# A change to a kernel

A Trainium2 kernel in Tile. Each change is traced through the code before it is run; then its result is given, and at the end why.

## The inputs

From the reference program:

~~~python
D_MODEL = 1024
BATCH = 1
SEQ = 512
DEPTH = 2
GROUP_WIDTH = D_MODEL // 4
MIX_WIDTH = 4 * GROUP_WIDTH
FOX_HEADS = 4
FOX_HEAD_DIM = GROUP_WIDTH // FOX_HEADS
Q_BLOCK = 128
GLA_HEADS = 4
GLA_DV = GROUP_WIDTH // GLA_HEADS
GLA_DK = GLA_DV // 2
GLA_GATE_RANK = 16
GLA_GATE_TAU = 16.0
GLA_CHUNK = 64
MLA_HEADS = 4
MLA_NOPE_DIM = 64
MLA_ROPE_DIM = 32
MLA_V_DIM = GROUP_WIDTH // MLA_HEADS
MLA_Q_LORA = 256
MLA_KV_LORA = 128
ROPE_THETA = 10000.0
SSM_D_INNER = GROUP_WIDTH
SSM_HEAD_DIM = 64
SSM_HEADS = SSM_D_INNER // SSM_HEAD_DIM
SSM_GROUPS = 2
SSM_STATE = 128
SSM_CONV = 4
SSM_CHUNK = 128
SSM_CONV_DIM = SSM_D_INNER + 2 * SSM_GROUPS * SSM_STATE
FFN_HIDDEN = -(-8 * D_MODEL // (3 * 256)) * 256
EPS = 1e-6
IN_COLS = sum(IN_SPLITS)
kernel_name = "hybrid_fox_gla_mla_ssd_block"
~~~

The reference program's inputs, by name, type and shape:

~~~text
x: float32 [1, 512, 1024]
positions: int32 [1, 512]
norm1: float32 [2, 1024]
w_in: float32 [2, 1024, 3000]
fox_f_bias: float32 [2, 4]
gla_gate_w2: float32 [2, 16, 128]
gla_gate_b: float32 [2, 128]
gla_out_norm: float32 [2, 64]
mla_q_norm: float32 [2, 256]
mla_w_uq: float32 [2, 256, 384]
mla_kv_norm: float32 [2, 128]
mla_w_ukv: float32 [2, 128, 512]
ssm_conv_w: float32 [2, 4, 768]
ssm_conv_b: float32 [2, 768]
ssm_dt_bias: float32 [2, 4]
ssm_A_log: float32 [2, 4]
ssm_D: float32 [2, 4]
ssm_norm: float32 [2, 256]
w_out: float32 [2, 1024, 1024]
norm2: float32 [2, 1024]
w_gate: float32 [2, 1024, 2816]
w_up: float32 [2, 1024, 2816]
w_down: float32 [2, 2816, 1024]
final_norm: float32 [1024]
~~~

## The kernel

This version passes the check below. Parts that the changes do not touch are left out, as marked.

~~~python
import numpy as np
import concourse.bass as bass
import concourse.tile as tile
from concourse import mybir
AF = mybir.ActivationFunctionType
ALU = mybir.AluOpType
F32 = mybir.dt.float32
F32R = mybir.dt.float32r
I32 = mybir.dt.int32
PSUM = bass.MemoryType.PSUM
P = 128
T = 512
NB = T // P
D = 1024
KC = D // P
HID = 2816
HC = HID // P
EPS = 1e-6
FQ, FK, FV, FF = 0, 256, 512, 768
GQ, GK, GV, GR, GG = 772, 900, 1028, 1284, 1540
MCQ, MCKV, MKR = 1556, 1812, 1940
SZ, SXBC, SDT = 1972, 2228, 2996
NEG = -1.0e30
TAU = 16.0
AHEAD = 2
RAWS, PARTS = 2, 3
LOOKAHEAD = 2
RATE_F, RATE_M, RATE_S, RATE_G = 2, 2, 1, 2
WARM = 11
ROPE_AT = 3
SECOND_HALF = 4
PAD = 72
FIRST = """N0 A0 P00 N1 A1 P10 P01 P11 N2 P02 P12 B0 N3 P03 P13 B1 N4 P04 P14 N5 P05 P15 N6 P06 P16 N7 P07 P17 W2 Q0 Q1 Q2 Q3
Q4 Q5 Q6 Q7"""
ORDERED = {mybir.EngineType.PE, mybir.EngineType.DVE, mybir.EngineType.Activation}
FRONT_COLS = (GR, GR + 128, SZ, SZ + 128) + tuple(SXBC + 128 * j for j in range(6))
RINGS = dict(a=8, b=8, c=8, l=8, rg=2, m=2, gv=2, fv=2, as_=4, at=4, g=6, f=6)
ACT_SET = "natural_log_exp_and_others"
HID_PARTS = ((0, 8), (8, 15), (15, 22))
def _rope_inv():
    return np.float32(10000.0) ** (-(np.arange(16, dtype=np.float32) / np.float32(16.0)))
def _unit(w):
    k = w.shape[0] // P
    return w.reshape(k, P, -1).transpose(1, 0, 2).reshape(P, -1)
def _weights(I, depth=2):
    units, shapes = [], []
    def add(*ws):
        u = np.concatenate([_unit(w) for w in ws], 1)
        shapes.append((u.shape[1] // ws[0].shape[1], ws[0].shape[1]))
        units.append(np.pad(u, ((0, 0), (0, 1024 - u.shape[1]))))
    for l in range(depth):
# ... lines 52 to 55 left out
        small = np.zeros((D, P), np.float32)
        for dst, src, n in ((0, FF, 4), (4, SDT, 4), (32, GG, 16), (64, MKR, 32), (96, MKR + 16, 16), (112, MKR, 16)):
            small[:, dst:dst + n] = win[:, src:src + n]
        add(small)
        for c0 in FRONT_COLS[2:] + (FK, FQ):
# ... lines 61 to 81 left out
def _columns(I):
    rows = [np.asarray(I[n]).reshape(-1, P) for n in ("norm1", "norm2", "ssm_conv_w", "ssm_conv_b", "gla_gate_b",
                                                     "mla_q_norm", "mla_kv_norm", "ssm_norm", "final_norm")]
    rows.append(np.tile(I["gla_out_norm"], (1, 2)))
    bc = np.stack([I[n] for n in ("fox_f_bias", "ssm_dt_bias", "ssm_A_log", "ssm_D")], 1).reshape(1, 32)
    d = np.repeat(np.asarray(I["ssm_D"]).reshape(4, 2), 64, 1).T
    c = np.arange(P) % 32
    rope = np.stack([_rope_inv()[c % 16], np.where(c < 16, -1.0, 1.0)], 1)
    return np.ascontiguousarray(np.concatenate([np.concatenate(rows).T, np.tile(bc, (P, 1)), d, rope], 1), np.float32)
def _pieces():
    full = 6.283185307179586476925286766559
    rest, out = full, []
    for bits in (8, 8, 8, 24):
        m, e = np.frexp(rest)
        q = np.floor(m * 2.0 ** bits) / 2.0 ** bits * 2.0 ** e
        out.append(float(np.float32(q)))
        rest = rest - out[-1]
    return out
def trunk(tc, I, out, shapes, depth=2):
    nc = tc.nc
    PE, V, S, G = nc.tensor, nc.vector, nc.scalar, nc.gpsimd
    def blk(i, n=P):
        return slice(i * n, (i + 1) * n)
    from contextlib import ExitStack
    with ExitStack() as es:
        pool = lambda name, bufs=1, **k: es.enter_context(tc.tile_pool(name=name, bufs=bufs, **k))
        cp = pool("const")
        xp = pool("resid")
        ap = pool("act", bufs=8)
        wp = pool("weights", bufs=3)
        sp = pool("small", bufs=1)
        mp = pool("mix", bufs=1)
        sp.tile([P, PAD], F32, tag="pad", name="pad")
# ... lines 115 to 117 left out
        def ps_proj(name):
            return pj.tile([P, T], F32, tag="pj", name=name)
        def ps_mix(name):
            return pm.tile([P, T], F32, tag="pm", name=name)
        def ps_acc(name):
            return pa.tile([P, T], F32, tag="pa", name=name)
        def tmp(tag, name, cols=T, dt=F32, parts=P):
            return mp.tile([parts, cols], dt, tag=tag, bufs=RINGS[tag], name=name)
        xT = [xp.tile([P, T], F32, name=f"xT{k}") for k in range(KC)]
        def load_x(k):
            nc.sync.dma_start(xT[k], I["x"][k])
        pcv = cp.tile([P, 176], F32, name="pcv")
        nc.scalar.dma_start(pcv[:, :152], I["columns"])
        col = lambda i: pcv[:, i:i + 1]
        bc = pcv[:, 114:146].rearrange("p (l c) -> p l c", l=2)
        dcol = pcv[:, 146:150].rearrange("p (l c) -> p l c", l=2)
        rc = pcv[:, 150:152]
        ones = cp.tile([P, P], F32, name="ones")
        V.memset(ones, 1.0)
        onec = ones[:, 0:1]
        ident = cp.tile([P, P], F32, name="ident")
        G.affine_select(ident, ones, pattern=[[-1, P]], compare_op=ALU.is_equal, fill=0.0, base=0,
                        channel_multiplier=1)
        pps = ps_mix("pps")
        for _ in range(WARM):
            PE.matmul(pps[:, P:2 * P], lhsT=ones, rhs=ones, start=True, stop=True)
        S.preload_act_table_set(ACT_SET)
        tri = cp.tile([P, P], F32, name="tri")
        G.affine_select(tri, ones, pattern=[[1, P]], compare_op=ALU.is_ge, fill=0.0, base=0,
                        channel_multiplier=-1)
        zeros = tmp("f", "zeros", P)
        V.memset(zeros, 0.0)
        maskT = cp.tile([P, P], F32, name="maskT")
        G.affine_select(maskT, zeros, pattern=[[1, P]], compare_op=ALU.is_ge, fill=NEG, base=0,
                        channel_multiplier=-1)
        maskA = cp.tile([P, T], F32, name="maskA")
        V.memset(maskA, 0.0)
        G.affine_select(maskA[:, 384:512], zeros, pattern=[[-1, P]], compare_op=ALU.is_ge, fill=-NEG, base=0,
                        channel_multiplier=1)
        ones_h = cp.tile([P, P], F32, name="ones_h")
        V.memset(ones_h, 0.0)
        V.memset(ones_h[0:64, 0:64], 1.0)
        V.memset(ones_h[64:128, 64:128], 1.0)
        gmask = cp.tile([P, 64], I32, name="gmask")
        sel = cp.tile([72, 4, P], F32R, name="sel")
        def selectors():
            for half in range(2):
                V.tensor_copy(gmask[blk(half, 64)], tri[blk(half, 64), blk(half, 64)])
            for h in range(4):
                V.tensor_tensor(sel[:, h, :], ident[0:72, 4 + h:5 + h].broadcast_to((72, P)),
                                ident[0:72, 68 + h:69 + h].broadcast_to((72, P)), op=ALU.add)
        gsgn = cp.tile([P, 8], F32, name="gsgn")
        gbias = cp.tile([P, 2, 8], F32, name="gbias")
        gfac = cp.tile([P, 2, 8], F32, name="gfac")
        def gate_constants():
            V.memset(gsgn[:, 0:4], -1.0)
            V.memset(gsgn[:, 4:8], 1.0)
            V.tensor_tensor(gbias, bc[:, :, 0:8], gsgn.unsqueeze(1).broadcast_to((P, 2, 8)), op=ALU.mult)
            V.memset(gfac, -1.0)
            S.activation(gfac[:, :, 4:8], bc[:, :, 8:12], AF.Exp)
            V.tensor_scalar(gfac[:, :, 4:8], gfac[:, :, 4:8], -1.0, None, op0=ALU.mult)
        cs = cp.tile([P, T], F32, name="cs")
        def rope_angles():
            ang, kk, ab = tmp("g", "ang"), tmp("g", "kk"), tmp("g", "ab")
            posi = tmp("g", "posi", T, I32)
            nc.scalar.dma_start(posi, I["positions"].broadcast_to((P, T)))
            V.tensor_copy(ang, posi)
            V.tensor_scalar(ang, ang, rc[:, 0:1], None, op0=ALU.mult)
# ... lines 186 to 192 left out
            V.tensor_scalar(ab, ab, -1.0, float(np.pi / 2), op0=ALU.mult, op1=ALU.add)
            V.memset(cs[0:64], 1.0)
            return ang, ab
        def rope_tables(ang, ab):
            S.activation(cs[64:96], ab[64:96], AF.Sin)
            last = S.activation(cs[96:128], ang[96:128], AF.Sin)
            V.tensor_scalar(cs[96:128], cs[96:128], rc[96:128, 1:2], None, op0=ALU.mult)
            return last
        class Weights:
            def __init__(self):
                self.loaded, self.ready, self.n = [], [], 0
            def load(self, parts=1):
                i, (nk, ncol) = self.n, shapes[self.n]
                self.n += 1
                raw = wp.tile([P, 1024], F32, tag="wr", bufs=RAWS, name=f"wr{i}")
                self.loaded.append((raw, i, nk, ncol))
                for c in (blk(j, nk * ncol // parts) for j in range(parts)):
                    nc.sync.dma_start(raw[:, c], I["weights"][i][:, c])
                    yield
            def split(self, pieces=1):
                if not self.loaded:
                    list(self.load())
                raw, i, nk, ncol = self.loaded.pop(0)
                n = nk * ncol
                h, lo = (wp.tile([P, 1024], F32R, tag=f"w{c}", bufs=PARTS, name=f"w{c}{i}") for c in "hl")
                for c in (blk(j, n // pieces) for j in range(pieces)):
                    S.copy(h[:, c], raw[:, c])
                    V.tensor_tensor(lo[:, c], raw[:, c], h.bitcast(F32)[:, c], op=ALU.subtract)
                    yield h, lo
                self.ready.append(tuple(t[:, :n].rearrange("p (k c) -> p k c", k=nk) for t in (h, lo)))
            def prefetch(self, n):
                while (self.n < len(shapes) or self.loaded) and len(self.ready) < n:
                    for _ in self.split():
                        pass
            def get(self):
                self.prefetch(AHEAD + 1)
                return self.ready.pop(0)
        W = Weights()
        def prod(ps, w, act, c0=0, ks=None, t=slice(0, T), nk=None):
            wh, wl = w
            n = len(act) if ks is None else nk or KC
            for k in range(n) if ks is None else ks:
                ah, al = (a[:, t] for a in act[k])
                PE.matmul(ps, lhsT=wh[:, k, c0:c0 + P], rhs=ah, start=k == 0, stop=False)
                PE.matmul(ps, lhsT=wl[:, k, c0:c0 + P], rhs=ah, start=False, stop=False)
                last = PE.matmul(ps, lhsT=wh[:, k, c0:c0 + P], rhs=al, start=False, stop=k == n - 1)
            return last
        def prod_tok(ps, parts, b):
            n = len(parts)
            for k, ((ah, al), wh, wl) in enumerate(parts):
                PE.matmul(ps, lhsT=ah[:, blk(b)], rhs=wh, start=k == 0, stop=False)
                PE.matmul(ps, lhsT=ah[:, blk(b)], rhs=wl, start=False, stop=False)
                PE.matmul(ps, lhsT=al[:, blk(b)], rhs=wh, start=False, stop=k == n - 1)
        def rsqrt(ps, n, tag, name, r=None):
            v, t = tmp(tag, f"{name}v"), tmp(tag, f"{name}t")
            r = tmp(tag, f"{name}r") if r is None else r
            V.tensor_scalar(v, ps, 1.0 / n, EPS, op0=ALU.mult, op1=ALU.add)
            S.activation(t, v, AF.Ln)
            S.activation(r, t, AF.Exp, scale=-0.5)
            S.activation(t, r, AF.Square)
            V.scalar_tensor_tensor(v, t, -0.5, v, op0=ALU.mult, op1=ALU.mult)
            V.scalar_tensor_tensor(r, v, 1.5, r, op0=ALU.add, op1=ALU.mult)
            return r
        def rsqrt_col(src, name, n=NB):
            v, t = (sp.tile([P, n], F32, tag=f"rc{i}", name=f"{name}{i}") for i in "vt")
            r = sp.tile([P, n], F32, tag="rcr", bufs=2, name=f"{name}c")
            V.tensor_scalar(v, src, 1.0 / D, EPS, op0=ALU.mult, op1=ALU.add)
            S.activation(t, v, AF.Ln)
            S.activation(r, t, AF.Exp, scale=-0.5)
            V.tensor_tensor(t, r, r, op=ALU.mult)
            V.scalar_tensor_tensor(v, t, -0.5, v, op0=ALU.mult, op1=ALU.mult)
            V.scalar_tensor_tensor(r, v, 1.5, r, op0=ALU.add, op1=ALU.mult)
            return r
        class Norm:
            def __init__(self, g0, name):
                self.g0, self.name, self.act, self.acc = g0, name, [], None
            def chunk(self, k, src=None):
                name, g = self.name, col(self.g0 + k)
                src = xT[k] if src is None else src
                ah = ap.tile([P, T], F32R, tag="ah", name=f"{name}h{k}")
                al = ap.tile([P, T], F32R, tag="al", name=f"{name}l{k}")
                high = S.activation(ah, src, AF.Copy, scale=g)
                low = V.scalar_tensor_tensor(al, src, g, ah.bitcast(F32), op0=ALU.mult, op1=ALU.subtract)
                self.act.append((ah, al))
                self.last = high, low
            def square(self, k, adds=None):
                if k == 0:
                    self.acc = tmp("g", f"{self.name}acc")
                    S.activation(self.acc, xT[k], AF.Square)
                else:
                    sq = tmp("f", f"{self.name}q{k}")
                    square = S.activation(sq, xT[k], AF.Square)
                    (adds or (V if k == KC - 1 else G)).tensor_tensor(self.acc, self.acc, sq, op=ALU.add)
                    return square
            def columns(self):
                self.ps = ps_mix(f"{self.name}ms")
                for b in range(NB):
                    PE.matmul(self.ps[:, b:b + 1], lhsT=self.acc[:, blk(b)], rhs=onec, start=True, stop=True)
                self.col = rsqrt_col(self.ps[:, 0:4], self.name)
            def spread(self):
                dg = tmp("f", f"{self.name}dg")
                V.tensor_tensor(dg.rearrange("p (b t) -> p b t", b=NB), ident.unsqueeze(1).broadcast_to((P, NB, P)),
                                self.col.unsqueeze(2).broadcast_to((P, NB, P)), op=ALU.mult)
                ps = ps_mix(f"{self.name}sp")
                PE.matmul(ps, lhsT=ones, rhs=dg, start=True, stop=True)
                r = sp.tile([P, T], F32, tag="rn", name=f"{self.name}r")
                S.copy(r, ps)
                return r
            def first_two(self, pa_, pb_, split=KC - 1, with_col=True):
                wa, wb = W.get(), W.get()
                for ks in (range(split), range(split, KC)):
                    for ps, w in ((pa_, wa), (pb_, wb)):
                        last = prod(ps, w, self.act, ks=ks)
                if self.acc is None:
                    high, low = self.last
                    with tc.issue_after(high.ins), tc.issue_after(low.ins):
                        for k in range(KC):
                            self.square(k, V)
                with tc.issue_after(last.ins):
                    if with_col:
                        self.columns()
                        return self.spread()
                    ps = ps_mix(f"{self.name}ms")
                    PE.matmul(ps, lhsT=ones, rhs=self.acc, start=True, stop=True)
                    return rsqrt(ps, D, "f", self.name, sp.tile([P, T], F32, tag="rn", name=f"{self.name}r"))
        def mix_tile(name):
            return tmp("m", f"{name}mix")
        def mix_operand(src, name):
            h = ap.tile([P, T], F32R, tag="ah", name=f"{name}mh")
            lo = ap.tile([P, T], F32R, tag="al", name=f"{name}ml")
            S.copy(h, src)
            V.tensor_tensor(lo, src, h.bitcast(F32), op=ALU.subtract)
            return h, lo
        def joint_gates(l, sm, res):
            ps = ps_mix(f"jg{l}")
            for b in range(NB):
                PE.transpose(ps[:, 8 * b:8 * b + 8], sm[0:8, blk(b)], ident[0:8, 0:8])
            j = lambda nm: sp.tile([P, 4, 8], F32, tag=f"j{nm}", name=f"j{nm}{l}")
            f2 = lambda t: t.rearrange("p b c -> p (b c)")
            bcast = lambda t: t.unsqueeze(1).broadcast_to((P, 4, 8))
            y, e, s, s2, p, spl, a, csum, tot = (j(n) for n in ("y", "e", "s", "q", "p", "sp", "a", "cs", "tot"))
            V.tensor_tensor(y, ps[:, 0:32].rearrange("p (b c) -> p b c", b=4), bcast(gsgn), op=ALU.mult)
            V.tensor_tensor(y, y, bcast(gbias[:, l, :]), op=ALU.add)
            V.scalar_tensor_tensor(e, y, -1.0, y, op0=ALU.mult, op1=ALU.max)
            S.activation(e, e, AF.Exp, scale=-1.0)
            V.tensor_scalar(s, e, 2.0, None, op0=ALU.add)
            V.reciprocal(s, s)
            V.tensor_tensor(s, e, s, op=ALU.mult)
            V.tensor_tensor(s2, s, s, op=ALU.mult)
            V.tensor_scalar(p, s2, 2.0 / 17, None, op0=ALU.mult)
            for k in range(7, 0, -1):
                V.scalar_tensor_tensor(p, p, 2.0 / (2 * k + 1), s2, op0=ALU.add, op1=ALU.mult)
            V.scalar_tensor_tensor(p, p, 2.0, s, op0=ALU.add, op1=ALU.mult)
            V.scalar_tensor_tensor(spl, y, 0.0, p, op0=ALU.max, op1=ALU.add)
            V.tensor_tensor(a, spl, bcast(gfac[:, l, :]), op=ALU.mult)
            yield
            pc_ = ps_mix(f"jc{l}")
            PE.matmul(pc_[:, 0:32], lhsT=tri, rhs=f2(a), start=True, stop=True)
            PE.matmul(pc_[:, 32:64], lhsT=ones, rhs=f2(a), start=True, stop=True)
            V.tensor_copy(f2(csum), pc_[:, 0:32])
            V.tensor_copy(f2(tot), pc_[:, 32:64])
            pre = sp.tile([P, 3, 4], F32, tag="jpre", name=f"jpre{l}")
            V.tensor_copy(pre[:, 0, :], tot[:, 0, 0:4])
            for b in (1, 2):
                V.tensor_tensor(pre[:, b, :], pre[:, b - 1, :], tot[:, b, 0:4], op=ALU.add)
            V.tensor_tensor(csum[:, 1:4, 0:4], csum[:, 1:4, 0:4], pre, op=ALU.add)
            yield
            pr = ps_mix(f"jr{l}")
            for b in range(NB):
                PE.transpose(pr[0:8, blk(b)], csum[:, b, :], ident)
            rows = sm[0:8]
            S.copy(rows, pr[0:8, :])
            rr = sp.tile([72, T], F32R, tag="jrr", name=f"jrr{l}")
            G.memset(rr.bitcast(F32), 0.0)
            V.tensor_copy(rr[0:8], rows)
            V.tensor_tensor(rr[64:72], rows, rr.bitcast(F32)[0:8], op=ALU.subtract)
            ncs = sp.tile([P, 4, 4], F32, tag="jn", name=f"jn{l}")
            V.tensor_scalar(ncs, csum[:, :, 4:8], -1.0, None, op0=ALU.mult)
            dec = sp.tile([P, 4, 4], F32, tag="jd", name=f"jd{l}")
            V.tensor_tensor(dec, ncs, tot[:, :, 4:8], op=ALU.add)
            res.update(rr=rr, spl=spl, ncs=ncs, dec=dec, tot=tot)
        def ssm(l, fr, g_, res):
            rr, spl, ncs, dec, tot = (g_[n] for n in ("rr", "spl", "ncs", "dec", "tot"))
            z, xs, Bm, Cm = fr[0:2], fr[2:4], fr[4:6], fr[6:8]
            S.activation(dec, dec, AF.Exp)
            V.tensor_tensor(dec, dec, spl[:, :, 4:8], op=ALU.mult)
            etot = sp.tile([P, 4, 4], F32, tag="jet", name=f"jet{l}")
            S.activation(etot, tot[:, :, 4:8], AF.Exp)
            lt = lambda nm: tmp("l", f"{nm}{l}")
            xdt, xdc, bt, st = ([lt(f"{nm}{i}") for i in range(2)] for nm in ("xdt", "xdc", "bt", "st"))
            for b0 in (0, 2):
                ps = ps_mix(f"xt{l}_{b0}")
                for b in (b0, b0 + 1):
                    for c in range(2):
                        PE.transpose(ps[:, blk(2 * (b - b0) + c)], xs[c][:, blk(b)], ident)
                v4 = lambda t: t.rearrange("p (b h d) -> p b h d", b=2, h=4)
                bc4 = lambda t: t.unsqueeze(3).broadcast_to((P, 2, 4, 64))
# ... lines 390 to 392 left out
            for g in range(2):
                ps = ps_mix(f"bt{l}_{g}")
                for b in range(3):
                    PE.transpose(ps[:, blk(b)], Bm[g][:, blk(b)], ident)
                S.copy(bt[g][:, 0:384], ps[:, 0:384])
            yield
            sv = [st[0][:, 0:256], st[0][:, 256:512], st[1][:, 0:256]]
            for b in range(3):
                ps = ps_mix(f"st{l}_{b}")
                for g in range(2):
                    PE.matmul(ps[:, blk(g)], lhsT=bt[g][:, blk(b)], rhs=xdc[b // 2][:, blk(2 * (b % 2) + g)], start=True,
                              stop=True)
                if b == 0:
                    V.tensor_copy(sv[0], ps[:, 0:256])
                else:
                    for h in range(4):
                        V.scalar_tensor_tensor(sv[b][:, blk(h, 64)], sv[b - 1][:, blk(h, 64)], etot[:, b, h:h + 1],
                                               ps[:, blk(h, 64)], op0=ALU.mult, op1=ALU.add)
            yield
            for g in range(2):
                sc = ps_mix(f"sc{l}_{g}")
                for b in range(NB):
                    PE.matmul(sc[:, blk(b)], lhsT=Bm[g][:, blk(b)], rhs=Cm[g][:, blk(b)], start=True, stop=True)
                y = ps_acc(f"y{l}_{g}")
                scs = tmp("g", f"scs{l}_{g}")
                S.copy(scs, sc)
                ws, ces = [], []
                for hh in range(2):
                    h = 2 * g + hh
                    pb = ps_mix(f"pb{l}_{h}")
                    PE.matmul(pb, lhsT=sel[:, h, :], rhs=rr, start=True, stop=True)
                    ce = tmp("g", f"ce{l}_{h}", 384)
                    S.activation(ce, pb[:, P:T], AF.Exp)
# ... lines 426 to 428 left out
                    V.tensor_tensor(w, pb.rearrange("p (b l) -> p b l", b=4),
                                    maskT.unsqueeze(1).broadcast_to((P, 4, P)), op=ALU.add)
                    for b in range(NB):
                        S.activation(w[:, b, :], w[:, b, :], AF.Exp, bias=ncs[:, b, h:h + 1])
                    V.tensor_tensor(wf, wf, scs, op=ALU.mult)
                    ws.append(w)
                    ces.append(ce)
                    yield
                for b in range(NB):
                    for hh in range(2):
                        PE.matmul(y[blk(hh, 64), blk(b)], lhsT=xdt[b // 2][:, blk(4 * (b % 2) + 2 * g + hh, 64)],
                                  rhs=ws[hh][:, b, :], start=True, stop=not b)
                    for hh in range(2):
                        if b:
                            PE.matmul(y[blk(hh, 64), blk(b)], lhsT=sv[b - 1][:, blk(2 * g + hh, 64)],
                                      rhs=ces[hh][:, blk(b - 1)], start=False, stop=True)
                t = mix_tile(f"ssm{l}_{g}")
                V.scalar_tensor_tensor(t, xs[g], dcol[:, l, g:g + 1], y, op0=ALU.mult, op1=ALU.add)
                G.tensor_tensor(t, t, z[g], op=ALU.mult)
                q = tmp("g", f"sq{l}_{g}")
                S.activation(q, t, AF.Square)
                yield
                pn = ps_mix(f"sn{l}_{g}")
                PE.matmul(pn, lhsT=ones, rhs=q, start=True, stop=True)
                rn = rsqrt(pn, P, "g", f"sn{l}_{g}")
                V.scalar_tensor_tensor(t, t, col(100 + 2 * l + g), rn, op0=ALU.mult, op1=ALU.mult)
                res.append(t)
        def gla_gate(l, sm, res):
            w2 = sp.tile([48, P], F32, tag="w2", name=f"w2{l}")
            nc.gpsimd.dma_start(w2[32:48], I["gla_gate_w2"][l])
            pg = ps_mix(f"gg{l}")
            PE.matmul(pg, lhsT=w2[32:48], rhs=sm[32:48, :], start=True, stop=True)
            b2 = col(92 + l)
            mn, e = tmp("g", f"gmn{l}"), tmp("g", f"ge{l}")
            V.tensor_scalar(mn, pg, b2, 0.0, op0=ALU.add, op1=ALU.min)
            S.activation(e, pg, AF.Abs, bias=b2)
            S.activation(e, e, AF.Exp, scale=-1.0)
            S.activation(e, e, AF.Ln, bias=onec)
            G.tensor_tensor(mn, mn, e, op=ALU.subtract)
            yield
            restart = tmp("g", f"gre{l}")
            G.memset(restart, 1.0)
            G.memset(restart.rearrange("p (c t) -> p c t", c=8)[:, :, 0:1], 0.0)
            Gc = tmp("c", f"gG{l}")
            V.tensor_tensor_scan(Gc, restart, mn, 0.0, op0=ALU.mult, op1=ALU.add)
            res.append(Gc)
        def gla(l, q, k, v, rg, Gc, res):
# ... lines 476 to 478 left out
            dl, ek = tmp("g", f"gdl{l}"), tmp("g", f"gek{l}")
            V.tensor_tensor(c8(dl), G8, G8[:, :, 63:64].broadcast_to((P, 8, 64)), op=ALU.subtract)
            S.activation(ek, dl, AF.Exp, scale=-1.0 / TAU)
            G.tensor_tensor(ek, ek, k, op=ALU.mult)
            eq = tmp("c", f"gq{l}")
            S.activation(eq, Gc, AF.Exp, scale=1.0 / TAU)
            eg = sp.tile([P, 8], F32, tag="geg", name=f"geg{l}")
            V.tensor_copy(eg.unsqueeze(2), c8(eq)[:, :, 63:64])
            G.tensor_tensor(eq, eq, q, op=ALU.mult)
            yield
            pk = ps_mix(f"gk{l}")
            for b in range(NB):
                PE.transpose(pk[:, blk(b)], ek[:, blk(b)], ident)
            kt = tmp("at", f"gkt{l}")
            S.copy(kt, pk)
            d, e32 = tmp("g", f"gd{l}"), tmp("g", f"ge32{l}")
            V.tensor_tensor(c8(d), G8, G8[:, :, 31:32].broadcast_to((P, 8, 64)), op=ALU.subtract)
            S.activation(c8(e32)[:, :, 0:32], c8(d)[:, :, 0:32], AF.Exp, scale=-1.0 / TAU)
            S.activation(c8(e32)[:, :, 32:64], c8(d)[:, :, 32:64], AF.Exp, scale=1.0 / TAU)
            d2, eqd, ekd = tmp("g", f"gd2{l}"), tmp("g", f"geqd{l}"), tmp("g", f"gekd{l}")
            V.tensor_tensor(c16(d2), G16, G16[:, :, 15:16].broadcast_to((P, 16, 32)), op=ALU.subtract)
            S.activation(eqd, d2, AF.Exp, scale=1.0 / TAU)
            S.activation(ekd, d2, AF.Exp, scale=-1.0 / TAU)
            yield
            def roles(h):
                qs, ks = (tmp("a", f"{nm}{l}_{h}", parts=96) for nm in ("gqs", "gks"))
                a = 32 * h
                first = lambda t, a: c8(t[a:a + 32])[:, :, 0:32]
                second = lambda t, a: c8(t[a:a + 32])[:, :, 32:64]
                for t, src, ed, half in ((qs, q, eqd, second), (ks, k, ekd, first)):
                    G.memset(t, 0.0)
                    V.tensor_tensor(half(t, 0), half(src, a), half(e32, a), op=ALU.mult)
                    V.tensor_tensor(first(t, 32), first(src, a), first(ed, a), op=ALU.mult)
                    V.tensor_tensor(second(t, 64), second(src, a), second(ed, a), op=ALU.mult)
                return qs, ks
            st = [None]
            for c in range(7):
                hp = 64 * (c % 2)
                ps = ps_mix(f"gs{l}_{c}")
                for h in range(4):
                    PE.matmul(ps[blk(h, 32), 0:64], lhsT=kt[hp:hp + 64, 128 * (c // 2) + 32 * h:128 * (c // 2) + 32 * h + 32],
                              rhs=v[c // 4][hp:hp + 64, blk(4 * (c // 2 % 2) + h, 64)], start=True, stop=True)
                s = mp.tile([P, 64], F32, tag=f"gst{c}", name=f"gst{l}_{c}")
                if c:
                    V.scalar_tensor_tensor(s, st[-1], eg[:, c:c + 1], ps[:, 0:64], op0=ALU.mult, op1=ALU.add)
                else:
                    V.tensor_copy(s, ps[:, 0:64])
                st.append(s)
                if c % 2:
                    yield
            for pr in range(2):
                o = ps_acc(f"go{l}_{pr}")
                ats = []
                for hh in range(2):
                    h = 2 * pr + hh
                    qs, ks = roles(h)
                    pt = ps_mix(f"ga{l}_{h}")
                    for c in range(8):
                        hp = 64 * (c % 2)
                        PE.matmul(pt[hp:hp + 64, blk(c // 2, 64)], lhsT=ks[:, blk(c, 64)], rhs=qs[:, blk(c, 64)],
                                  start=True, stop=True)
                    at = tmp("at", f"gat{l}_{h}")
                    G.memset(at, 0.0)
                    at = at.rearrange("p (b i) -> p b i", b=4)
                    for hf in range(2):
                        sl = blk(hf, 64)
                        V.copy_predicated(at[sl, :, sl], gmask[sl].unsqueeze(1).broadcast_to((64, 4, 64)),
                                          pt[sl, 0:256].rearrange("p (c i) -> p c i", c=4))
                    ats.append(at)
                    yield
                for b in range(NB):
                    for hh in range(2):
                        PE.matmul(o[blk(hh, 64), blk(b)], lhsT=v[b // 2][:, blk(4 * (b % 2) + 2 * pr + hh, 64)],
                                  rhs=ats[hh][:, b, :], start=b == 0, stop=False, skip_group_check=True)
                for c in range(1, 8):
                    for hh in range(2):
                        h = 2 * pr + hh
                        PE.matmul(o[blk(hh, 64), blk(c, 64)], lhsT=st[c][blk(h, 32), :],
                                  rhs=eq[blk(h, 32), blk(c, 64)], start=False, stop=True, skip_group_check=True)
                sq = tmp("c", f"gsq{l}_{pr}")
                S.activation(sq, o, AF.Square)
                yield
                pn = ps_mix(f"gn{l}_{pr}")
                PE.matmul(pn, lhsT=ones_h, rhs=sq, start=True, stop=True)
                rn = rsqrt(pn, 64, "c", f"gn{l}_{pr}")
                V.scalar_tensor_tensor(sq, o, col(112 + l), rn, op0=ALU.mult, op1=ALU.mult)
                G.tensor_tensor(rg[pr], sq, rg[pr], op=ALU.mult)
                res.append(rg[pr])
        def attention(l, nm, terms, v, res):
            def front(h, qb):
                n, u = (qb + 1) * P, f"{nm}{l}_{h}_{qb}"
                ps = ps_mix(f"s{u}")
                for i, (q, k, d) in enumerate(terms[h]):
                    PE.matmul(ps[:, :n], lhsT=q[:d, blk(qb)], rhs=k[:d, :n], start=i == 0, stop=i == len(terms[h]) - 1)
                s = tmp("as_", f"as{u}")
                mx = sp.tile([P, 2], F32, tag="amx", bufs=6, name=f"mx{u}")
# ... lines 575 to 580 left out
            def turn(p, qb, ss):
                ts = []
                for k0 in range(0, qb + 1, 2):
                    kbs = range(k0, min(k0 + 2, qb + 1))
                    u, n = f"{nm}{l}_{p}_{qb}_{k0}", 2 * P * len(kbs)
                    pt = ps_mix(f"pt{u}")
                    for kb in kbs:
                        for hh in range(2):
                            PE.transpose(pt[:, blk(2 * (kb - k0) + hh)], ss[hh][:, blk(kb)], ident)
                    t = tmp("at", f"at{u}")
                    S.copy(t[:, :n], pt[:, :n])
                    ts.append(t)
                return ts
            def values(p, qb, ts, o):
                for kb in range(qb + 1):
                    for hh in range(2):
                        PE.matmul(o[blk(hh, 64), blk(qb)], lhsT=v[kb // 2][:, blk(4 * (kb % 2) + 2 * p + hh, 64)],
                                  rhs=ts[kb // 2][:, blk(2 * (kb % 2) + hh)], start=kb == 0, stop=kb == qb)
            blocks = [(p, qb) for p in range(2) for qb in range(NB)]
            o, held, turned = None, [], []
            for j in range(len(blocks) + 2):
                if j < len(blocks):
                    while len(terms) <= 2 * blocks[j][0] + 1:
                        yield
                if j >= 2:
                    p, qb = blocks[j - 2]
                    if qb == 0:
                        o = ps_acc(f"{nm}o{l}_{p}")
                    values(p, qb, turned.pop(0), o)
                    if qb == NB - 1:
                        res.append(mix_operand(o, f"{nm}{l}_{p}"))
                if j < len(blocks):
                    p, qb = blocks[j]
                    held.append([front(2 * p, qb)])
                    yield
                    held[-1].append(front(2 * p + 1, qb))
                if 0 < j <= len(blocks):
                    turned.append(turn(*blocks[j - 1], held.pop(0)))
                yield
        def latents(l, nm, chunks, g0, res):
            sqs = []
            for i, c in enumerate(chunks):
                sq = tmp("f", f"msq{nm}{l}_{i}")
                S.activation(sq, c, AF.Square)
                sqs.append(sq)
            if len(sqs) == 2:
                G.tensor_tensor(sqs[0], sqs[0], sqs[1], op=ALU.add)
            yield
            ps = ps_mix(f"mn{nm}{l}")
            PE.matmul(ps, lhsT=ones, rhs=sqs[0], start=True, stop=True)
            rn = rsqrt(ps, P * len(chunks), "f", f"mr{nm}{l}")
            yield
            for i, c in enumerate(chunks):
                V.scalar_tensor_tensor(c, c, col(g0 + i), rn, op0=ALU.mult, op1=ALU.mult)
                h = tmp("l", f"m{nm}h{l}_{i}", dt=F32R)
                lo = tmp("l", f"m{nm}l{l}_{i}", dt=F32R)
                S.copy(h, c)
                V.tensor_tensor(lo, c, h.bitcast(F32), op=ALU.subtract)
                res.append((h, lo))
        def last_part(us):
            acc, xg, banks, end = tmp("g", "nfacc"), [], {}, {}
            def feature(m, ps, t):
                V.tensor_tensor(xT[m][:, t], xT[m][:, t], ps[:, t], op=ALU.add)
                V.tensor_scalar(xg[m][:, t], xT[m][:, t], col(104 + m), None, op0=ALU.mult)
                sq = tmp("f", f"nfq{m}_{t.start}") if m else acc
                S.activation(sq[:, t], xT[m][:, t], AF.Square)
                if m == KC - 1:
                    end[t.start] = sq
                elif m:
                    (G if m < KC - 2 else V).tensor_tensor(acc[:, t], acc[:, t], sq[:, t], op=ALU.add)
            def turn(b, m, bank=None):
                if (b, m // 4) not in banks:
                    banks[b, m // 4] = bank(f"fo{b}_{m // 4}")
                PE.transpose(banks[b, m // 4][:, blk(m % 4)], xg[m][:, blk(b)], ident)
            pair = []
            for m in range(KC):
                xg.append(ap.tile([P, T], F32, tag="ah", name=f"xg{m}"))
# ... lines 658 to 663 left out
                for b in range(2):
                    turn(b, m, ps_acc if m >= 4 else ps_mix)
            def part(i, half, ks):
                m, ps, w = pair[i]
                t = blk(half, 256)
                last = prod(ps[:, t], w, us, ks=ks, t=t, nk=len(us))
                if ks[-1] == len(us) - 1:
                    feature(m, ps, t)
                return last
            def finish(half):
                bs = range(2 * half, 2 * half + 2)
                for m in range(4, KC) if half else (6, 7):
                    for b in bs:
                        turn(b, m, ps_acc)
                ps = ps_mix(f"fms{half}")
                for b in bs:
                    for sq in (acc, end[256 * half]):
                        PE.matmul(ps[:, b % 2:b % 2 + 1], lhsT=sq[:, blk(b)], rhs=onec, start=sq is acc,
                                  stop=sq is not acc)
                rc = rsqrt_col(ps[:, 0:2], f"nf{half}", 2)
                for h in range(2):
# ... lines 685 to 705 left out
            def __init__(self):
                self.act = []
            def start(self, gen, rate=1):
                self.act.append((gen, rate))
            def step(self):
                for item in list(self.act):
                    for _ in range(item[1]):
                        if next(item[0], self) is self:
                            self.act.remove(item)
                            break
            def drain(self, *gens):
                while any(g in [a[0] for a in self.act] for g in gens):
                    self.step()
        R = Runner()
# ... lines 720 to 729 left out
        def first(op):
            k = int(op[-1])
            if op[0] == "N":
                norm.chunk(k)
            elif op[0] == "A":
                halves.append(W.split(2))
                w2.append([t.rearrange("p (k c) -> p k c", k=KC) for t in next(halves[k])])
            elif op[0] == "B":
                list(halves[k])
                W.ready.pop()
            elif op[0] == "W":
                list(W.split())
            elif op[0] == "P":
                j = int(op[1])
                prod(ps2[j], w2[j], norm.act, ks=[k])
            elif op[0] == "Q":
                squares = norm.square(k, V)
                return squares
# ... lines 748 to 754 left out
        for l in range(depth):
# ... lines 756 to 762 left out
            sm = sp.tile([P, T], F32, tag="sm", name=f"sm{l}")
# ... lines 764 to 797 left out
            def behind(gen):
                for i in range(99):
                    with tc.issue_after(silu.ins):
                        if next(gen, gen) is gen:
                            return
                    yield
# ... lines 804 to 806 left out
            def plain(tag, name, scale=1.0):
                ps = ps_proj(f"{name}{l}")
                prod(ps, W.get(), act)
                t = tmp(tag, f"{name}t{l}")
                V.scalar_tensor_tensor(t, ps, scale, r, op0=ALU.mult, op1=ALU.mult)
                R.step()
                return t
            def tokens(tag):
                v = [tmp(tag, f"{tag}{l}_{i}") for i in range(2)]
                ws = [W.get(), W.get()]
                parts = [(act[k], ws[k // 4][0][:, k % 4, :], ws[k // 4][1][:, k % 4, :]) for k in range(KC)]
                for b in range(NB):
                    ps = ps_proj(f"{tag}p{l}_{b}")[:, 0:256]
                    prod_tok(ps, parts, b)
                    S.activation(v[b // 2][:, blk(b % 2, 256)], ps, AF.Copy, scale=rcol[:, b:b + 1])
                    if b % 2:
                        R.step()
                return v
# ... lines 825 to 963 left out
_INS = ["x", "positions", "norm1", "w_in", "fox_f_bias", "gla_gate_w2", "gla_gate_b", "gla_out_norm",
        "mla_q_norm", "mla_w_uq", "mla_kv_norm", "mla_w_ukv", "ssm_conv_w", "ssm_conv_b", "ssm_dt_bias",
        "ssm_A_log", "ssm_D", "ssm_norm", "w_out", "norm2", "w_gate", "w_up", "w_down", "final_norm"]
def kernel(**inputs):
# ... lines 968 to 974 left out
    arrays, I = {}, {}
    for n, a in laid.items():
        arrays[f"in_{n}_dram"] = a = np.ascontiguousarray(a)
        I[n] = nc.dram_tensor(f"in_{n}_dram", a.shape, mybir.dt.from_np(a.dtype), kind="ExternalInput").ap()
    out = nc.dram_tensor("out_0_dram", (1, T, D), F32, kind="ExternalOutput").ap()
# ... lines 980 to 984 left out
~~~

## The check

Each version is built for the chip and then run in the instruction-level simulator with its race detector on. The run must end, and the outputs must be finite and agree with the reference within bounds. A version can fail by a data race, a semaphore race, a deadlock, NaN or inf, wrong values, a read of memory that it has not written, or a refusal by the build. The simulator fills memory that was never written with NaN and refuses most reads of bytes that still belong to an earlier tile. Tile gives a tile its slot at its first write; tiles of one tag take their slots in the order in which the code first writes them, while other ready work may be reordered; a deadlock over slots is found when the kernel is built. The race detector takes semaphore waits and drains, with what follows from them, as order. Queue order serves between TensorE's matmuls and transposes, except in the row-tile case below; on another engine it does not order a compute instruction's write after an earlier compute instruction's read, whatever the distance. It also counts as data races, when nothing orders them, two engines on one PSUM bank and 32-partition quadrant, reads included; two matmuls from different row tiles of one tiling mode into one bank and quadrant; and two Pool instructions in which different Q7 cores both read or both write the same 16 partitions, the cores being counted from each operand's start partition. A wait on an engine's compute instruction covers its earlier compute instructions. Most reads of SBUF or PSUM bytes last written under another tensor's name are refused, padding included.

## Change 1, to the kernel above

~~~diff
--- before.py
+++ after.py
@@ -29,7 +29,7 @@
 WARM = 11
 ROPE_AT = 3
 SECOND_HALF = 4
-PAD = 72
+PAD = 120
 FIRST = """N0 A0 P00 N1 A1 P10 P01 P11 N2 P02 P12 B0 N3 P03 P13 B1 N4 P04 P14 N5 P05 P15 N6 P06 P16 N7 P07 P17 W2 Q0 Q1 Q2 Q3
 Q4 Q5 Q6 Q7"""
 ORDERED = {mybir.EngineType.PE, mybir.EngineType.DVE, mybir.EngineType.Activation}
@@ -132,7 +132,8 @@
         bc = pcv[:, 114:146].rearrange("p (l c) -> p l c", l=2)
         dcol = pcv[:, 146:150].rearrange("p (l c) -> p l c", l=2)
         rc = pcv[:, 150:152]
-        ones = cp.tile([P, P], F32, name="ones")
+        ones_r = cp.tile([P, P], F32R, name="ones")
+        ones = ones_r.bitcast(F32)
         V.memset(ones, 1.0)
         onec = ones[:, 0:1]
         ident = cp.tile([P, P], F32, name="ident")
@@ -154,10 +155,11 @@
         V.memset(maskA, 0.0)
         G.affine_select(maskA[:, 384:512], zeros, pattern=[[-1, P]], compare_op=ALU.is_ge, fill=-NEG, base=0,
                         channel_multiplier=1)
-        ones_h = cp.tile([P, P], F32, name="ones_h")
-        V.memset(ones_h, 0.0)
-        V.memset(ones_h[0:64, 0:64], 1.0)
-        V.memset(ones_h[64:128, 64:128], 1.0)
+        ones_h = cp.tile([P, P], F32R, name="ones_h")
+        oh = ones_h.bitcast(F32)
+        V.memset(oh, 0.0)
+        V.memset(oh[0:64, 0:64], 1.0)
+        V.memset(oh[64:128, 64:128], 1.0)
         gmask = cp.tile([P, 64], I32, name="gmask")
         sel = cp.tile([72, 4, P], F32R, name="sel")
         def selectors():
@@ -243,6 +245,14 @@
                 PE.matmul(ps, lhsT=ah[:, blk(b)], rhs=wh, start=k == 0, stop=False)
                 PE.matmul(ps, lhsT=ah[:, blk(b)], rhs=wl, start=False, stop=False)
                 PE.matmul(ps, lhsT=al[:, blk(b)], rhs=wh, start=False, stop=k == n - 1)
+        def col_sums(name, src, tag, w=ones_r):
+            h, lo = (tmp(tag, f"{name}{c}", dt=F32R) for c in "hl")
+            S.copy(h, src)
+            V.tensor_tensor(lo, src, h.bitcast(F32), op=ALU.subtract)
+            ps = ps_mix(name)
+            PE.matmul(ps, lhsT=w, rhs=h, start=True, stop=False)
+            PE.matmul(ps, lhsT=w, rhs=lo, start=False, stop=True)
+            return ps
         def rsqrt(ps, n, tag, name, r=None):
             v, t = tmp(tag, f"{name}v"), tmp(tag, f"{name}t")
             r = tmp(tag, f"{name}r") if r is None else r
@@ -290,11 +300,16 @@
                     PE.matmul(self.ps[:, b:b + 1], lhsT=self.acc[:, blk(b)], rhs=onec, start=True, stop=True)
                 self.col = rsqrt_col(self.ps[:, 0:4], self.name)
             def spread(self):
-                dg = tmp("f", f"{self.name}dg")
-                V.tensor_tensor(dg.rearrange("p (b t) -> p b t", b=NB), ident.unsqueeze(1).broadcast_to((P, NB, P)),
-                                self.col.unsqueeze(2).broadcast_to((P, NB, P)), op=ALU.mult)
+                high = sp.tile([P, NB], F32R, tag="rch", name=f"{self.name}ch")
+                low = sp.tile([P, NB], F32, tag="rcl", name=f"{self.name}cl")
+                V.tensor_copy(high, self.col)
+                V.tensor_tensor(low, self.col, high.bitcast(F32), op=ALU.subtract)
                 ps = ps_mix(f"{self.name}sp")
-                PE.matmul(ps, lhsT=ones, rhs=dg, start=True, stop=True)
+                for part in (high.bitcast(F32), low):
+                    dg = tmp("f", f"{self.name}dg", dt=F32R)
+                    V.tensor_tensor(dg.rearrange("p (b t) -> p b t", b=NB), ident.unsqueeze(1).broadcast_to((P, NB, P)),
+                                    part.unsqueeze(2).broadcast_to((P, NB, P)), op=ALU.mult)
+                    PE.matmul(ps, lhsT=ones_r, rhs=dg, start=part is not low, stop=part is low)
                 r = sp.tile([P, T], F32, tag="rn", name=f"{self.name}r")
                 S.copy(r, ps)
                 return r
@@ -312,8 +327,7 @@
                     if with_col:
                         self.columns()
                         return self.spread()
-                    ps = ps_mix(f"{self.name}ms")
-                    PE.matmul(ps, lhsT=ones, rhs=self.acc, start=True, stop=True)
+                    ps = col_sums(f"{self.name}ms", self.acc, "f")
                     return rsqrt(ps, D, "f", self.name, sp.tile([P, T], F32, tag="rn", name=f"{self.name}r"))
         def mix_tile(name):
             return tmp("m", f"{name}mix")
@@ -330,7 +344,8 @@
             j = lambda nm: sp.tile([P, 4, 8], F32, tag=f"j{nm}", name=f"j{nm}{l}")
             f2 = lambda t: t.rearrange("p b c -> p (b c)")
             bcast = lambda t: t.unsqueeze(1).broadcast_to((P, 4, 8))
-            y, e, s, s2, p, spl, a, csum, tot = (j(n) for n in ("y", "e", "s", "q", "p", "sp", "a", "cs", "tot"))
+            y, e, s, s2, p, spl, tot = (j(n) for n in ("y", "e", "s", "q", "p", "sp", "tot"))
+            a, csum = e, s
             V.tensor_tensor(y, ps[:, 0:32].rearrange("p (b c) -> p b c", b=4), bcast(gsgn), op=ALU.mult)
             V.tensor_tensor(y, y, bcast(gbias[:, l, :]), op=ALU.add)
             V.scalar_tensor_tensor(e, y, -1.0, y, op0=ALU.mult, op1=ALU.max)
@@ -448,8 +463,7 @@
                 q = tmp("g", f"sq{l}_{g}")
                 S.activation(q, t, AF.Square)
                 yield
-                pn = ps_mix(f"sn{l}_{g}")
-                PE.matmul(pn, lhsT=ones, rhs=q, start=True, stop=True)
+                pn = col_sums(f"sn{l}_{g}", q, "g")
                 rn = rsqrt(pn, P, "g", f"sn{l}_{g}")
                 V.scalar_tensor_tensor(t, t, col(100 + 2 * l + g), rn, op0=ALU.mult, op1=ALU.mult)
                 res.append(t)
@@ -511,21 +525,23 @@
                     V.tensor_tensor(first(t, 32), first(src, a), first(ed, a), op=ALU.mult)
                     V.tensor_tensor(second(t, 64), second(src, a), second(ed, a), op=ALU.mult)
                 return qs, ks
+            banks = [ps_mix(f"gs{l}_{i}") for i in range(2)]
+            adds = [banks[c % 2][:, blk(c // 2, 64)] for c in range(7)]
+            for c in (0, 2, 4, 6, 1, 3, 5):
+                hp = 64 * (c % 2)
+                for h in range(4):
+                    PE.matmul(adds[c][blk(h, 32)],
+                              lhsT=kt[hp:hp + 64, 128 * (c // 2) + 32 * h:128 * (c // 2) + 32 * h + 32],
+                              rhs=v[c // 4][hp:hp + 64, blk(4 * (c // 2 % 2) + h, 64)], start=True, stop=True)
             st = [None]
             for c in range(7):
-                hp = 64 * (c % 2)
-                ps = ps_mix(f"gs{l}_{c}")
-                for h in range(4):
-                    PE.matmul(ps[blk(h, 32), 0:64], lhsT=kt[hp:hp + 64, 128 * (c // 2) + 32 * h:128 * (c // 2) + 32 * h + 32],
-                              rhs=v[c // 4][hp:hp + 64, blk(4 * (c // 2 % 2) + h, 64)], start=True, stop=True)
                 s = mp.tile([P, 64], F32, tag=f"gst{c}", name=f"gst{l}_{c}")
                 if c:
-                    V.scalar_tensor_tensor(s, st[-1], eg[:, c:c + 1], ps[:, 0:64], op0=ALU.mult, op1=ALU.add)
+                    V.scalar_tensor_tensor(s, st[-1], eg[:, c:c + 1], adds[c], op0=ALU.mult, op1=ALU.add)
                 else:
-                    V.tensor_copy(s, ps[:, 0:64])
+                    V.tensor_copy(s, adds[c])
                 st.append(s)
-                if c % 2:
-                    yield
+            yield
             for pr in range(2):
                 o = ps_acc(f"go{l}_{pr}")
                 ats = []
@@ -558,8 +574,7 @@
                 sq = tmp("c", f"gsq{l}_{pr}")
                 S.activation(sq, o, AF.Square)
                 yield
-                pn = ps_mix(f"gn{l}_{pr}")
-                PE.matmul(pn, lhsT=ones_h, rhs=sq, start=True, stop=True)
+                pn = col_sums(f"gn{l}_{pr}", sq, "c", ones_h)
                 rn = rsqrt(pn, 64, "c", f"gn{l}_{pr}")
                 V.scalar_tensor_tensor(sq, o, col(112 + l), rn, op0=ALU.mult, op1=ALU.mult)
                 G.tensor_tensor(rg[pr], sq, rg[pr], op=ALU.mult)
@@ -626,8 +641,7 @@
             if len(sqs) == 2:
                 G.tensor_tensor(sqs[0], sqs[0], sqs[1], op=ALU.add)
             yield
-            ps = ps_mix(f"mn{nm}{l}")
-            PE.matmul(ps, lhsT=ones, rhs=sqs[0], start=True, stop=True)
+            ps = col_sums(f"mn{nm}{l}", sqs[0], "f")
             rn = rsqrt(ps, P * len(chunks), "f", f"mr{nm}{l}")
             yield
             for i, c in enumerate(chunks):
~~~

### Trace

1. Hunks in order.
- `PAD` 72 to 120: the `pad` tile.
- `ones` becomes an F32 view of the F32R tile `ones_r`; `ones_h` becomes F32R, written through `oh`.
- New `col_sums`: two F32R ring tiles, one `pm` tile, two matmuls.
- `spread`: new tags `rch`, `rcl`; two `dg` tiles of tag `f`, now F32R.
- `first_two`, `ssm`, `gla`, `latents`: a ones matmul is replaced by `col_sums` on tags `f`, `g`, `c`, `f`.
- `joint_gates`: `a` reuses `e`, `csum` reuses `s`; tags `ja`, `jcs` go.
- `gla`: seven state products go into two `pm` tiles; three yields become one.

2. Space. `ja` and `jcs` free 2 × 128 B. `rch` and `rcl` add 16 B each, padded to 32 B each. `PAD` adds 48 × 4 = 192 B. Net: −256 + 64 + 192 = 0. F32R tiles in rings `f`, `g`, `c` are [128, 512] of 4 bytes, the existing slot size. The footprint is unchanged.

3. `ones`. `V.memset(ones, 1.0)` writes the whole tile through the view before any read, and it is the same tile. F32 matmuls (`pps`, `columns`, `pc_`) take the F32 view with F32 partners. `col_sums` and `spread` pair `ones_r` with an F32R `rhs`. Does an F32R matmul operand written through an F32 view break a rule? The printed part of the passing code has one partial case: `G.memset(rr.bitcast(F32), 0.0)` writes rows 8–63 of `rr`, which `PE.matmul(pb, lhsT=sel[:, h, :], rhs=rr` reads as F32R. That shows the build takes a memset through such a view. 1.0 and 0.0 need no rounding. The Trainium skill does not say more about producers of float32r, so a small refusal risk remains. `ones_h` has one printed reader, the `col_sums` call, with F32R `h` and `lo`.

4. `col_sums` values. `h + lo` rebuilds `src` as in `mix_operand`. The first matmul has `start=True` over all 512 columns (one bank), the second accumulates. Output is [128, 512] with M = 128. PSUM gets fp32. The default `w=ones_r` binds at definition, after `ones_r` exists. Nothing else writes that bank between the two matmuls, since the tile is its own.

5. `spread`. `high.bitcast(F32)` is not `low`, so trip 1 has start True, stop False; trip 2 has start False, stop True. `dg` is fully written from `ident × part`; the entries are `high`, or `low` rounded, or 0. Column sums give `col` per token. `high` and `low` are [128, 4], written before they are read. Two live `f` tiles against a ring of 6 fit.

6. `joint_gates` aliasing. The last read of `e` is `V.tensor_tensor(s, e, s, op=ALU.mult)`; `a` is written later by VectorE on the same tile, so Tile tracks the write after read. The last read of `s` is `V.scalar_tensor_tensor(p, p, 2.0, s, ...)`; `csum` is first written after the yield by `V.tensor_copy(f2(csum), pc_[:, 0:32])`. `res` exports `rr, spl, ncs, dec, tot`, none of them aliased. The values hold.

7. `gla` banks, indices. `adds[c]`: c = 0, 2, 4, 6 in bank 0 at columns 0, 64, 128, 192; c = 1, 3, 5 in bank 1 at columns 0, 64, 128. `hp` is 0 for every bank 0 write and 64 for every bank 1 write. So each bank is written from one row tile only, and the different-row-tile conflict does not arise within these tiles. Each h writes quadrant h.

8. Do repeated `start=True` writes spoil earlier results? The Trainium skill, "PSUM — Partial Sum Buffer", states that the first-matmul flag clears written-bits over bank and quadrant, not data. Each product is a single start/stop matmul, with nothing accumulated afterwards. At c = 2 the bits of c = 0 are cleared and its data stays readable. Its warning about two open groups does not apply, since every group closes at once.

9. VectorE reading a bank while TensorE writes it? In trace order all 28 matmuls precede the first read. `V.tensor_copy(s, adds[0])` reads bank 0, a same-bank pair of two engines in one tile, which Tile serialises behind the bank 0 writes. The `scalar_tensor_tensor` has one PSUM tensor input, `adds[c]`, which is legal. Both banks are written and read with no yield between, so at most two `pm` slots are held. The `pm` size is left out, but `ssm` already holds `sc` while taking others, and `pb` follows only after `S.copy(scs, sc)`; a ring of one would stall: bank 1's first write needs bank 0 released, which needs the read at c = 2, which needs `st` from c = 1, which reads bank 1. So two slots are needed. `pj`, `pm`, `pa` share 8 banks, which makes `pm` below 2 unlikely; not confirmed.

10. Ring `g` (6), `ssm`. Order for g = 0: scs, ce, w, ce, w (the `w` tag is left out), q, then h, lo, v, t, r. After the `y` matmuls scs, ce, w are dead. q dies at `lo`, h and lo die at the matmuls, v, t, r live together. Peak own use is three, as before. Interleaved `gla` takes dl, ek, d, e32, d2, eqd, ekd; e32, eqd, ekd live until `roles(3)`. With three held by `gla`, three remain, enough for q, h, lo, since v can follow q's release. A cycle needs `roles(3)` to depend on `ssm`'s stalled tile; if slots come from a free pool no such stall forms. The interleaving lines are left out.

11. Ring `c` (8), `gla`. Long-lived: Gc (dead after d2), eq (live to the pr = 1 matmuls), possibly q, k. pr = 0 takes sq, h, lo, v, t, r; sq lives to `G.tensor_tensor(rg[pr], sq, ...)`. Peak: eq, sq, h, lo, or eq, sq, v, t, r, plus q, k: 7 of 8. Under strict rotation, order q, k, Gc, eq, sq, h, lo, v, t would put t on q's slot, while q is read by `roles(2)` later in trace. That read does not depend on t's data, only possibly on queue order; Tile may reorder ready work, and h's freed slot serves. Other users of `c` are left out.

12. Ring `f` (6). `latents`: sq0, sq1, h, lo, v, t, r; sq1 dies at the add, sq0 at `lo`. `rn` lives across a yield, as before. Two interleaved `latents` peak near six, with early releases that depend on nothing later. `first_two` reads `acc` (tag `g`) and takes h, lo, v, t.

13. Weighing. No fault is certain in the printed lines. The riskiest new access is the packed state products, closed by `banks[c % 2]` matching `hp = 64 * (c % 2)`. Remaining risks: a slot deadlock from two extra ring tiles and the shifted yields, then a float32r refusal. The forecast is a pass.

Verdict before the run: it passes the check (chance of passing: 70 in 100).

### Result

The version passed the check. It also gave the right result on a Trainium2 chip.

## Why change 1 passed

A near version failed with a data race:

~~~text
PsumBankConflict: PSUM bank conflict (core 0): PE WRITE(gs0_1942) and the earlier PE WRITE(gs0_1942) both use PSUM bank 2, partitions 0-31, and nothing orders them: the earlier instruction is PE instruction #909 and engine PE is only synchronized with PE instructions through #896. PSUM collision: two Tensor Engine matmuls from different row tiles (stationary operands at SBUF partitions 0 and 64, tiling mode 64x32) write the same PSUM bank quadrant (partitions 0-31 and 0-31) without ordering. The PE array runs different row tiles of one tiling mode concurrently; on trn2 this is NRT error 1004 (PSUM_COLLISION) at 4 or more fp32 columns per matmul and silently wrong sums at 1-2 columns.
[cut]
~~~

From that version to this one:

~~~diff
--- before.py
+++ after.py
@@ -30,5 +30,5 @@
 ROPE_AT = 3
 SECOND_HALF = 4
-PAD = 72
+PAD = 120
 FIRST = """N0 A0 P00 N1 A1 P10 P01 P11 N2 P02 P12 B0 N3 P03 P13 B1 N4 P04 P14 N5 P05 P15 N6 P06 P16 N7 P07 P17 W2 Q0 Q1 Q2 Q3
 Q4 Q5 Q6 Q7"""
@@ -526,9 +526,10 @@
                     V.tensor_tensor(second(t, 64), second(src, a), second(ed, a), op=ALU.mult)
                 return qs, ks
-            ps = ps_mix(f"gs{l}")
-            for c in range(7):
+            banks = [ps_mix(f"gs{l}_{i}") for i in range(2)]
+            adds = [banks[c % 2][:, blk(c // 2, 64)] for c in range(7)]
+            for c in (0, 2, 4, 6, 1, 3, 5):
                 hp = 64 * (c % 2)
                 for h in range(4):
-                    PE.matmul(ps[blk(h, 32), blk(c, 64)],
+                    PE.matmul(adds[c][blk(h, 32)],
                               lhsT=kt[hp:hp + 64, 128 * (c // 2) + 32 * h:128 * (c // 2) + 32 * h + 32],
                               rhs=v[c // 4][hp:hp + 64, blk(4 * (c // 2 % 2) + h, 64)], start=True, stop=True)
@@ -537,7 +538,7 @@
                 s = mp.tile([P, 64], F32, tag=f"gst{c}", name=f"gst{l}_{c}")
                 if c:
-                    V.scalar_tensor_tensor(s, st[-1], eg[:, c:c + 1], ps[:, blk(c, 64)], op0=ALU.mult, op1=ALU.add)
+                    V.scalar_tensor_tensor(s, st[-1], eg[:, c:c + 1], adds[c], op0=ALU.mult, op1=ALU.add)
                 else:
-                    V.tensor_copy(s, ps[:, blk(c, 64)])
+                    V.tensor_copy(s, adds[c])
                 st.append(s)
             yield
~~~

The riskiest place is the packing of the seven `gla` state products into shared PSUM tiles. Their stationary operand `kt[hp:hp + 64, ...]` starts at `hp = 64 * (c % 2)`, so even chunks run in the row tile at partition 0 and odd chunks in the one at partition 64. Head h writes quadrant h in both. The deciding rule is in the Trainium skill, "PSUM — Partial Sum Buffer", and the message repeats it: two TensorE writes from different row tiles of one tiling mode into one bank and quadrant collide when nothing orders them, here even on disjoint columns.

The near version wrote all seven chunks into one tile, `ps[blk(h, 32), blk(c, 64)]`. Its message names `gs0_1942` twice, stationary operands at partitions 0 and 64, and partitions 0-31. That is h = 0 of an even and an odd chunk, likely c = 0 and c = 1.

This version selects `banks[c % 2]`, the same parity as `hp`. Each tile is [128, 512] fp32, 2 KiB per partition, a whole bank. Chunks 0, 2, 4, 6 go to one bank and 1, 3, 5 to the other, so each bank sees one row tile. The original kernel was protected by a separate `ps_mix` tile per chunk. Every product has `start=True, stop=True`, so cleared written-bits spoil no sum. The near version on a chip: not run.

The trace in hindsight. The forecast was right. Step 7 decided it, matching `banks[c % 2]` to `hp`; steps 8 and 9 closed the written-bits and the VectorE reads. Step 3 says the memset "writes rows 8–63 of `rr`"; it writes all 72 rows, and rows 8–63 are those not overwritten afterwards. Step 10's "Peak own use is three" holds only if `w` is not on tag `g`, a left-out line. Step 9 says `ssm` "already holds `sc` while taking others"; between `sc` and `S.copy(scs, sc)` the only PSUM tile that the printed lines take is `y`, a `ps_acc` tile, so that is no evidence about `pm`. Step 9 guessed the `pm` size; steps 10 to 12 rested on left-out interleaving and tags. The result settles the open doubts: the build found no slot deadlock and accepted these float32r operands written by memset through an F32 view, and the chip run gave the right result.

To carry over. When several small-K matmuls are packed into one PSUM tile, list each one's stationary start partition and output quadrant. Writes from different row tiles of one tiling mode into the same quadrant need different banks, or a wait or an explicit drain between them; disjoint columns are not enough.
